# A change to a kernel

A Trainium2 kernel in raw Bass. Each change is traced through the code before it is run; then its result is given, and at the end why.

## The inputs

From the reference program:

~~~python
D_MODEL = 1024
BATCH = 1
SEQ = 256
DEPTH = 2
DEC_BATCH = 8
DEC_SEQ = 8
PAST_LEN = 2048
PAGE_SIZE = 128
N_META = 16
GDN_HEADS = 4
GDN_DK = 128
GDN_DV = 128
GDN_QK_W = GDN_HEADS * GDN_DK
GDN_V_W = GDN_HEADS * GDN_DV
GDN_CONV = 4
GDN_CONV_CH = 2 * GDN_QK_W + GDN_V_W
CHUNK = 64
SC_CH = D_MODEL - GDN_V_W
SC_CONV = 3
D_FF = 2816
NORM_EPS = 1e-6
L2_EPS = 1e-6
OFF_Q = 0
OFF_K = OFF_Q + GDN_QK_W
OFF_V = OFF_K + GDN_QK_W
OFF_Z = OFF_V + GDN_V_W
OFF_BETA = OFF_Z + GDN_V_W
OFF_A = OFF_BETA + GDN_HEADS
OFF_B = OFF_A + GDN_HEADS
OFF_C = OFF_B + SC_CH
OFF_H = OFF_C + SC_CH
PROJ_W = OFF_H + SC_CH
kernel_name = "hymba_gdn_shortconv_macaron_step"
_drawn_inputs = setup_inputs
def setup_inputs(seed: int = 0) -> dict:
    key = jax.random.key(seed)
    ks = jax.random.split(key, 20)
    nrm = jax.random.normal
    dt = jnp.exp(jax.random.uniform(ks[9], (DEPTH, GDN_HEADS), minval=math.log(1e-3), maxval=math.log(1e-1)))
    return {
        "x_prompt": nrm(ks[0], (BATCH, SEQ, D_MODEL), jnp.float32),
        "x_sample": nrm(ks[1], (DEC_BATCH, DEC_SEQ, D_MODEL), jnp.float32),
        "state_gdn": 0.1 * nrm(ks[2], (DEPTH, DEC_BATCH, GDN_HEADS, GDN_DK, GDN_DV), jnp.float32),
        "cache_gdn_conv": nrm(ks[3], (DEPTH, DEC_BATCH, GDN_CONV - 1, GDN_CONV_CH), jnp.float32),
        "cache_sconv": nrm(ks[4], (DEPTH, DEC_BATCH, SC_CONV - 1, SC_CH), jnp.float32),
        "meta_tokens": nrm(ks[5], (N_META, D_MODEL), jnp.float32),
        "w_in": nrm(ks[6], (DEPTH, D_MODEL, PROJ_W), jnp.float32) * D_MODEL ** -0.5,
        "w_out": nrm(ks[7], (DEPTH, D_MODEL, D_MODEL), jnp.float32) * D_MODEL ** -0.5,
        "conv_gdn": nrm(ks[8], (DEPTH, GDN_CONV, GDN_CONV_CH), jnp.float32) * GDN_CONV ** -0.5,
        "conv_sc": nrm(ks[10], (DEPTH, SC_CONV, SC_CH), jnp.float32) * SC_CONV ** -0.5,
        "a_log": jnp.log(jax.random.uniform(ks[11], (DEPTH, GDN_HEADS), minval=1.0, maxval=16.0)),
        "dt_bias": dt + jnp.log(-jnp.expm1(-dt)),
        "gdn_norm": 1.0 + 0.01 * nrm(ks[12], (DEPTH, GDN_DV), jnp.float32),
        "norm_gains": 1.0 + 0.01 * nrm(ks[13], (DEPTH, 6, D_MODEL), jnp.float32),
        "ffn1_gate": nrm(ks[14], (DEPTH, D_MODEL, D_FF), jnp.float32) * D_MODEL ** -0.5,
        "ffn1_up": nrm(ks[15], (DEPTH, D_MODEL, D_FF), jnp.float32) * D_MODEL ** -0.5,
        "ffn1_down": nrm(ks[16], (DEPTH, D_FF, D_MODEL), jnp.float32) * D_FF ** -0.5,
        "ffn2_gate": nrm(ks[17], (DEPTH, D_MODEL, D_FF), jnp.float32) * D_MODEL ** -0.5,
        "ffn2_up": nrm(ks[18], (DEPTH, D_MODEL, D_FF), jnp.float32) * D_MODEL ** -0.5,
        "ffn2_down": nrm(ks[19], (DEPTH, D_FF, D_MODEL), jnp.float32) * D_FF ** -0.5,
    }
def setup_inputs(seed=0):
    import zlib
    import numpy as np
    out = dict(_drawn_inputs(seed))
    spreads = {}
    factors = {}
    for name, (base, spread) in spreads.items():
        noise = np.random.default_rng([zlib.crc32(name.encode()), seed]).standard_normal(out[name].shape)
        drawn = base * np.exp(spread * noise) if base else spread * noise
        out[name] = jnp.asarray(drawn.astype(out[name].dtype))
    for name, factor in factors.items():
        out[name] = (out[name] * factor).astype(out[name].dtype)
    return out
~~~

## The kernel

This version passes the check below. Parts that the changes do not touch are left out, as marked.

~~~python
import itertools
from contextlib import ExitStack
import numpy as np
import concourse.bass as bass
from concourse import mybir
F32 = mybir.dt.float32
F32R = mybir.dt.float32r
ALU = mybir.AluOpType
ACT = mybir.ActivationFunctionType
P = 128
DEPTH = 2
D_MODEL = 1024
KT = D_MODEL // P
HEADS = 4
N_PROMPT, N_META = 256, 16
SEQS, SEQ_T = 8, 8
N_SAMPLE = SEQS * SEQ_T
T = N_PROMPT + N_SAMPLE + N_META
TT = 3
TP = TT * P
C_TILE = 2
# ... lines 22 to 25 left out
QKV_T = 12
# ... lines 27 to 37 left out
AT_IN = N_UP + N_DOWN
AT_OUT = AT_IN + N_IN
# ... lines 40 to 45 stand in the diff
PR_DOWN = (N_UP, PR_UP[1] + N_UP)
PR_IN = N_UP + N_DOWN
PR_OUT = PR_IN + 2 * N_IN
# ... lines 49 to 64 stand in the diff
READS = 2 * HEADS
# ... lines 66 to 81 left out
def delta_stages():
    after = {("kst",): [(("vt", C_TILE), LAG)]}
    for n, t in enumerate(ORDER):
        levels = LEVELS[t]
        after["vt", t] = []
        after["unit", t] = []
# ... lines 88 to 105 stand in the diff
        after["o_inv", t] = [(("o_cols", t), LAG)]
        after["rob", t] = [(("o_inv", t), 1)]
# ... lines 108 to 114 stand in the diff
        after["val_lo", half] = [(("val_hi", half), 1)]
        after["val_twin", half] = [(("val_lo", half), 1)]
    pairs = [(h, half) for half in range(2) for h in range(HEADS)]
    for k, (h, half) in enumerate(pairs):
# ... lines 119 to 154 left out
    for i, at in conv_at.items():
# ... lines 156 to 168 left out
        at = (TILE_OF["z", n] + 1 - first) * PARTS
# ... lines 170 to 184 left out
    after = delta_stages()
    followers = {name: [] for name in after}
    for name, before in after.items():
# ... lines 188 to 197 left out
    at = {}
    def fill(now):
        chosen, products = [], 0
# ... lines 201 to 233 left out
    for step in mixer_steps():
        if step[0] in EVACUATED_BY and step != ("o", C_TILE):
# ... lines 236 to 241 left out
    def __init__(self, sem, per_layer=0, by=1):
        self.sem, self.per, self.by = sem, per_layer, by
    def at(self, n, layer=0):
        return (layer * self.per + n + 1) * self.by
class Chain:
    def __init__(self, engine, sem):
        self.engine, self.sem, self.n = engine, sem, 0
    def step(self, ins):
        ins.then_inc(self.sem, 1)
        self.n += 1
        self.engine.wait_ge(self.sem, self.n)
def decoder_trunk(nc, io):
    ctx = ExitStack()
    with ctx:
# ... lines 256 to 264 left out
        def sb(name, shape, dt=F32):
            return place(name, shape, dt, region(size(shape)))
        def stack(at, *specs):
            out = []
            for name, shape, dt in specs:
                out.append(place(name, shape, dt, at))
                at += (size(shape) + 31) // 32 * 32
            return out, at
# ... lines 273 to 285 left out
        EPSC = sb("EPSC", [P, 2])
        HIST_G = sb("HIST_G", [P, DEPTH, QKV_T, SEQS, G_HIST])
# ... lines 288 to 293 stand in the diff
        sq_at = region(3 * TP * 4)
        (SQX0, SQX1, ACCY), sq_end = stack(sq_at, ("SQX0", [P, TP], F32), ("SQX1", [P, TP], F32), ("ACCY", [P, TP], F32))
# ... lines 296 to 307 left out
        SEQ_EL = sb("SEQ_EL", [P, HEADS, SEQS + 1])
        SEQ_GB = sb("SEQ_GB", [P, HEADS, SEQS + 1])
# ... lines 310 to 316 stand in the diff
        (QKV, UEXT, ZS, BY, QKM), at = stack(
            at, ("QKV", [P, QKV_T, TP], F32), ("UEXT", [P, 4, S_LEN], F32), ("ZS", [P, HEADS, T], F32),
# ... lines 319 to 324 stand in the diff
        SQ8 = place("SQ8", [P, KT, T], F32, at - size([P, KT, T]))
# ... lines 326 to 329 left out
        (VS, CV0, CV1, RB2), at = stack(g_at, ("VS", [P, TT, HEADS, P], F32), ("CV0", [P, G_LEN], F32),
                                   ("CV1", [P, G_LEN], F32), ("RB2", [P, T], F32))
# ... lines 332 to 337 left out
        (DA, EGB, KST), at = stack(y_at, ("DA", [P, TT, HEADS, P], F32), ("EGB", [P, HEADS, P], F32),
                                   ("KST", [P, HEADS, P], F32))
# ... lines 340 to 342 left out
        KSP, VSP = [KSP0, KSP1], [VSP0, VSP1]
# ... lines 344 to 350 stand in the diff
        def sig(name, per, by=1):
            return Signal(ctx.enter_context(nc.semaphore(name)), per, by)
        def sem(name):
            return ctx.enter_context(nc.semaphore(name))
        in_x = [sem(f"in_x{m}") for m in range(KT)]
        in_par, in_masks, in_hist, in_gate = sem("in_par"), sem("in_masks"), sem("in_hist"), sem("in_gate")
# ... lines 357 to 359 left out
        raw_in = [[sig(f"raw_in{i}_{half}", 0, 16) for half in range(2)] for i in range(SLOTS)]
# ... lines 361 to 367 stand in the diff
        x_cols, x_root, x_inv, x_rows, x_rb = (sig(n, 3) for n in ("x_cols", "x_root", "x_inv", "x_rows", "x_rb"))
# ... lines 369 to 373 left out
        tap0, conv_done = sig("tap0", QKV_T + 4), sig("conv_done", QKV_T)
# ... lines 375 to 380 left out
        new_hist, qk_hist = sig("new_hist", 2), sig("qk_hist", 1)
        key_norm, seq_copied = sig("key_norm", 1), sig("seq_copied", 1)
        small = sig("small", 1 + TT)
        to_act, to_dve = sig("to_act", 3 + TT), sig("to_dve", 1 + TT)
# ... lines 385 to 391 stand in the diff
        seq_spread = sig("seq_spread", 2 * HEADS)
        key_hi, key_lo, key_twin = sig("key_hi", 2), sig("key_lo", 2), sig("key_twin", 2)
        val_hi, val_lo, val_twin = sig("val_hi", 2), sig("val_lo", 2), sig("val_twin", 2)
        o_inv, o_full = sig("o_inv", TT), sig("o_full", TT)
# ... lines 396 to 398 left out
        def mask(name, width=P):
            return MK[:, MASKS.index(name), 0:width]
        def heads_of(ap):
            return ap.unsqueeze(1).to_broadcast([P, HEADS, P])
# ... lines 403 to 408 left out
        def bank(i):
# ... lines 410 to 425 stand in the diff
        GCOL = CUM[:, 24:36].rearrange("p (t h) -> p t h", t=TT)
# ... lines 427 to 431 left out
        Y_ROWS, X_ROWS = PS[:, 7, 0:TP], PS[:, 6, 0:TP]
# ... lines 433 to 452 left out
        STEPS = mixer_steps()
# ... lines 454 to 456 left out
        NTH = {step: sum(other[0] == step[0] for other in STEPS[:n]) for n, step in enumerate(STEPS)}
        SEQ_NAMES = [name for name in GROUP_ORDER if name[0] == "sn"]
        SEQ_BUF = [SB0, SB1]
        def quad(n):
            return slice(n * QUAD, (n + 1) * QUAD)
# ... lines 462 to 468 stand in the diff
            chunks = [n % CHUNKS for n in range(slot_of(layer, c), layer * CHUNKS + c, SLOTS)]
# ... lines 470 to 484 left out
        def hidden(buf, c, n):
# ... lines 486 to 492 stand in the diff
                    if at <= c < at + N_UP:
# ... lines 494 to 498 left out
            def load_half(layer, c, half):
                slot, cols = slot_of(layer, c), piece(c, half)
                sp.dma_start(RAW[slot][:, cols], source(layer, c)[:, cols]).then_inc(raw_in[slot][half].sem, 16)
# ... lines 502 to 508 stand in the diff
                sp.dma_start(X[:, m, :], io["x"][:, m, :]).then_inc(in_x[m], 16)
            sp.dma_start(PAR_ALL[:, :, :], io["par"]).then_inc(in_par, 16)
# ... lines 511 to 518 left out
            sp.dma_start(MK[:, 0:2, :], io["masks"][:, 0:2, :]).then_inc(in_ones, 16)
            load(0, 2)
            for layer in range(DEPTH):
                for c in range(CHUNKS):
# ... lines 523 to 528 stand in the diff
                        sp.dma_start(HIST_G[:, :, :, :, :], io["hist_g"]).then_inc(in_hist, 16)
                        sp.dma_start(HIST_S[:, :, :, :, :], io["hist_s"]).then_inc(in_hist, 16)
                        sp.dma_start(GATE_P[:, :, :, :], io["gate_p"].partition_broadcast(P)).then_inc(in_gate, 16)
                    if c == 4 and layer > 0:
                        sp.wait_ge(w8_lo.sem, w8_lo.at(0, layer - 1))
                        sp.dma_start(W8R[:, :], io["w_8"][layer]).then_inc(w8_in.sem, 16)
                    if c == 8:
                        if layer > 0:
                            sp.wait_ge(states_out.sem, states_out.at(1, layer - 1))
                        sp.dma_start(SEQ_S[:, :, :, :], io["states"][layer]).then_inc(states_in.sem, 16)
                    if (layer, c) >= (0, SLOTS):
                        load(layer, c)
            for g in range(KT // 2):
                sp.wait_ge(y_done.sem, y_done.at(g))
# ... lines 543 to 549 stand in the diff
            for buf in (*SQX, *SQY, ACCX):
# ... lines 551 to 553 left out
            for layer in range(DEPTH):
# ... lines 555 to 567 left out
                for step in STEPS:
                    what, t = step[0], step[-1]
                    if what == "evac" and TILES[t][0] == "qkv":
                        n = TILES[t][1]
                        pool.wait_ge(proj_read.sem, proj_read.at(t, layer))
                        pool.tensor_copy(NEW_G[:, n, 0, :], EXT[:, n, G_SEQ0 - G_HIST:G_SEQ0])
# ... lines 574 to 579 stand in the diff
                            pool.dma_start(io["new_g"][layer], NEW_G[:, :, :, :]).then_inc(hist_out.sem, 16)
                    elif what == "evac" and TILES[t][0] == "h":
# ... lines 582 to 585 left out
                        if n == 3:
                            ins.then_inc(new_hist.sem, 1)
                            pool.wait_ge(new_hist.sem, new_hist.at(1, layer))
                            pool.dma_start(io["new_s"][layer], NEW_S[:, :, :, :]).then_inc(hist_out.sem, 16)
                pool.wait_ge(evac["dve"].sem, evac["dve"].at(LEFT_PSUM["st", 1][1], layer))
                pool.dma_start(io["state_p"][layer], PR_S[:, :, :]).then_inc(states_out.sem, 16)
                pool.wait_ge(evac["dve"].sem, evac["dve"].at(LEFT_PSUM[SEQ_NAMES[-1]][1], layer))
# ... lines 593 to 599 stand in the diff
                if layer == DEPTH:
                    return
                slot, cols = slot_of(layer, c), piece(c, half)
                act.wait_ge(*landed(layer, c, half))
                act.activation(WH[slot][:, cols], RAW[slot][:, cols], ACT.Copy).then_inc(split_hi.sem, 1)
# ... lines 605 to 705 left out
            def evacuated(ins):
                ins.then_inc(evac["act"].sem, 1)
            def group(name, layer):
                act.wait_ge(filled.sem, filled.at(GROUP_INDEX[name], layer))
                return heads_bank(name)
# ... lines 711 to 715 left out
            def mixer(layer):
                act.preload_act_table(ACT.Exp)
                for step in STEPS:
# ... lines 719 to 751 left out
                    elif what == "gb":
                        act.wait_ge(dd_raw.sem, dd_raw.at(NTH[step], layer))
                        act.activation(DA[:, t, :, :], DA[:, t, :, :], ACT.Exp).then_inc(dd_exp.sem, 1)
                        evacuated(act.activation(QKM[:, t, :, :], heads_bank(step), ACT.Exp))
                    elif what == "vt":
                        act.wait_ge(key_norm.sem, key_norm.at(0, layer))
# ... lines 758 to 768 stand in the diff
                        for q in sorted(KEY_HI[t], key=lambda q: q != t):
                            ins = act.activation(KSP[t][quad(q), :, :], KTL[quad(t), C_TILE, :, :], ACT.Copy)
                        ins.then_inc(key_hi.sem, 1)
                    elif what == "key_twin":
                        act.wait_ge(key_lo.sem, key_lo.at(NTH["key_lo", t], layer))
                        one, two = KEY_LO[t]
# ... lines 775 to 782 left out
                        act.wait_ge(val_lo.sem, val_lo.at(NTH["val_lo", t], layer))
# ... lines 784 to 837 left out
            for layer in range(DEPTH):
                ffn(layer, 0)
                act.wait_ge(w8_in.sem, w8_in.at(0, layer))
                if layer > 0:
                    act.wait_ge(small.sem, small.at(0, layer - 1))
                act.activation(W8X[:, :, 0:2 * HEADS], W8R[:, :].rearrange("p (k c) -> p k c", k=KT),
                               ACT.Copy).then_inc(w8_hi.sem, 1)
                boundary(layer, 0)
                mixer(layer)
                boundary(layer, 1)
# ... lines 848 to 854 stand in the diff
                if layer == DEPTH:
                    return
                slot, cols = slot_of(layer, c), piece(c, half)
                dve.wait_ge(split_hi.sem, split_hi.at(PIECE[c] + half, layer))
                dve.tensor_tensor(WL[slot][:, cols], RAW[slot][:, cols], WH[slot][:, cols].bitcast(F32),
                                  ALU.subtract).then_inc(split_lo.sem, 1)
# ... lines 861 to 1002 left out
            def group(name, layer):
                dve.wait_ge(filled.sem, filled.at(GROUP_INDEX[name], layer))
                return heads_bank(name)
            def evacuated(ins):
                ins.then_inc(evac["dve"].sem, 1)
# ... lines 1008 to 1011 left out
            def mixer(layer):
                for step in STEPS:
# ... lines 1014 to 1078 left out
                    elif what == "unit":
# ... lines 1080 to 1119 stand in the diff
                        ks = group(step, layer)
# ... lines 1121 to 1138 left out
                        dve.wait_ge(key_hi.sem, key_hi.at(NTH["key_hi", t], layer))
# ... lines 1140 to 1142 left out
                        dve.wait_ge(val_hi.sem, val_hi.at(NTH["val_hi", t], layer))
# ... lines 1144 to 1150 left out
                        dve.wait_ge(val_twin.sem, val_twin.at(NTH["val_twin", half], layer))
# ... lines 1152 to 1225 left out
            for layer in range(DEPTH):
                ffn(layer, 0)
                dve.wait_ge(w8_hi.sem, w8_hi.at(0, layer))
                dve.tensor_tensor(W8X[:, :, 2 * HEADS:], W8R[:, :].rearrange("p (k c) -> p k c", k=KT),
                                  W8X[:, :, 0:2 * HEADS].bitcast(F32), ALU.subtract).then_inc(w8_lo.sem, 1)
                boundary(layer, 0)
                mixer(layer)
                boundary(layer, 1)
# ... lines 1234 to 1240 stand in the diff
                pe.matmul(out, wh, xl, start=False, stop=False)
# ... lines 1242 to 1245 left out
            def split(layer, c, half):
                pe.wait_ge(split_lo.sem, split_lo.at(PIECE[c] + half, layer))
# ... lines 1248 to 1308 left out
            def ffn(layer, s):
# ... lines 1310 to 1328 left out
                def down_tile(m):
                    for half in range(2):
# ... lines 1331 to 1335 left out
                        for q in range(DH):
                            f = half * DH + q
                            if m == 0:
# ... lines 1339 to 1347 stand in the diff
                    pe.matmul(Y_COLS[:, t:t + 1], ACCY[:, tcols(t)], mask("ones", 1), start=(t == 0), stop=False)
                pe.wait_ge(y_sq.sem, y_sq.at(j * KT + KT - 1, layer))
                for t in range(TT):
# ... lines 1351 to 1358 stand in the diff
            def bank_free(name, layer):
                index = GROUP_INDEX[name]
                if index >= 3:
                    evacuated(GROUP_ORDER[index - 3], layer)
                if index == 2:
                    pe.wait_ge(proj_read.sem, proj_read.at(4, layer))
            def per_head_products(name, layer, lhsT, rhs, transpose=False):
                bank_free(name, layer)
                out = heads_bank(name)
                for h in range(HEADS):
                    if transpose:
                        ins = pe.transpose(out[:, h, :], lhsT(h), mask("ident"))
                    else:
                        ins = pe.matmul(out[:, h, :], lhsT(h), rhs(h), start=True, stop=True)
                ins.then_inc(filled.sem, 1)
# ... lines 1374 to 1377 left out
            def mixer(layer):
# ... lines 1379 to 1385 stand in the diff
                        entry(layer, 1, AT_IN, T, True)
                    elif what == "part":
                        _, i, part = step
# ... lines 1389 to 1445 left out
                    elif what == "x":
                        _, t, m = step
                        if m == 2:
# ... lines 1449 to 1477 stand in the diff
                        h, half = t // 2, t % 2
                        if t == 0:
                            pe.wait_ge(states_in.sem, states_in.at(0, layer))
                            pe.wait_ge(proj_read.sem, proj_read.at(3, layer))
                            pe.wait_ge(q_decayed.sem, q_decayed.at(ORDER.index(C_TILE), layer))
                        for s in range(half * SEQS // 2, (half + 1) * SEQS // 2):
                            own = slice(s * SEQ_T, (s + 1) * SEQ_T)
                            cols = slice(N_PROMPT + s * SEQ_T, N_PROMPT + (s + 1) * SEQ_T)
# ... lines 1486 to 1504 left out
                    elif what == "ks":
                        evacuated(("st", ORDER[ORDER.index(t) - 1]), layer)
# ... lines 1507 to 1514 stand in the diff
                        part = slice(META_AT, META_AT + N_META) if t == C_TILE else slice(0, P)
                        per_head_products(step, layer, lambda h: KTL[part, t, h, :], lambda h: NVP[part, t, h, :])
                    elif what == "o" and t != C_TILE:
                        evacuated(("nv", t), layer)
                        pe.wait_ge(q_decayed.sem, q_decayed.at(ORDER.index(t), layer))
# ... lines 1520 to 1526 left out
                    elif what == "sn":
                        _, h, half = step
                        pe.wait_ge(key_twin.sem, key_twin.at(NTH["key_twin", half], layer))
# ... lines 1530 to 1544 left out
                        pe.wait_ge(o_inv.sem, o_inv.at(NTH["o_inv", t], layer))
# ... lines 1546 to 1580 left out
def constants():
    at = np.arange(P)
    chunk = np.where(at < N_SAMPLE, at // SEQ_T, np.where(at < META_AT + N_META, SEQS, SEQS + 1))
    row, col = at[:, None], at[None, :]
    same = chunk[:, None] == chunk[None, :]
    found = {
        "ident": row == col, "ones": row >= 0, "incl_full": row <= col, "incl_seq": (row <= col) & same,
# ... lines 1588 to 1594 stand in the diff
        found[f"bar_{name}"] = np.where(found[f"incl_{name}"], 0.0, BARRED)
# ... lines 1596 to 1602 stand in the diff
def layout(a):
# ... lines 1604 to 1609 left out
    def pairs(w):
# ... lines 1611 to 1621 left out
    order = [first_of[kind] + n for kind, n in TILES]
# ... lines 1623 to 1634 stand in the diff
    }
# ... lines 1636 to 1639 left out
def kernel(**inputs):
# ... lines 1641 to 1643 left out
    arrays, io = {}, {}
    for name, a in layout({k: np.asarray(v) for k, v in inputs.items()}).items():
        arrays[f"in_{name}"] = np.ascontiguousarray(a)
        io[name] = nc.dram_tensor(f"in_{name}", a.shape, F32, kind="ExternalInput").ap()
    for name, shape in OUTS.items():
        io[name] = nc.dram_tensor(f"out_{name}", shape, F32, kind="ExternalOutput").ap()
# ... lines 1650 to 1658 left out
~~~

## The check

Each version is built for the chip and then run in the instruction-level simulator with its race detector on. The run must end, and the outputs must be finite and agree with the reference within bounds. A version can fail by a data race, a semaphore race, a deadlock, NaN or inf, wrong values, a read of memory that it has not written, or a refusal by the build. The simulator fills memory that was never written with NaN and refuses most reads of bytes that still belong to an earlier tile.

## Change 1, to the kernel above

~~~diff
--- before.py
+++ after.py
@@ -40,6 +40,7 @@
 CHUNKS = 2 * (N_UP + N_DOWN) + N_IN + N_OUT
 FIRST_CHUNK = (AT_UP[0], AT_IN, AT_UP[1])
 LAST_CHUNK = (AT_IN - 1, AT_UP[1] - 1, CHUNKS - 1)
+LAST_BUT_ONE = (LAST_CHUNK[0] - 1, LAST_CHUNK[2] - 1)
 SLOTS = 3
 OUT_BANK = [2, 0, 1, 3]
 PR_UP = (0, N_UP + N_DOWN + 2 * N_IN + 2 * N_OUT)
@@ -49,16 +50,15 @@
 PRODUCTS = 2 * (N_UP + N_DOWN) + 2 * N_IN + 2 * N_OUT
 C_GAIN, C_CG, C_CS, C_GN = 0, 48, 96, 108
 N_PAR = 109
-MASKS = ["ident", "ones", "incl_full", "incl_seq", "same_seq", "pair",
-         "lv2", "lv4", "lv8", "lv8_meta", "lv16", "lv32", "lv64",
-         "bar_full", "bar_seq"]
+MASKS = ["ident", "ones", "incl_full", "incl_seq", "same_seq", "bar_full", "bar_seq"]
+SMALL_MASKS = ["pair", "ident", "lv2", "lv4", "lv8", "lv8_meta", "lv16"]
 LEVELS = {0: [2, 4, 8, 16, 32, 64], 1: [2, 4, 8, 16, 32, 64], 2: [2, 4, 8]}
 ORDER = [2, 0, 1]
 PARTS = 3
 PART_KT = [(0, 3), (3, 6), (6, KT)]
 LAG = 2
 PER_SLOT = 2
-NO_PRODUCTS = ("unit", "nt", "o_inv", "o_low", "spread", "key_hi", "key_lo", "key_twin", "val_hi", "val_lo", "val_twin", "mirror")
+NO_PRODUCTS = ("unit", "nt", "o_inv", "o_low", "spread", "key_hi", "key_lo", "key_twin", "val_hi", "val_lo", "val_twin", "mirror", "place")
 SQUARE = 32
 BEHIND = ("rob", "o_inv", "o_low")
 QUAD = 32
@@ -88,18 +88,23 @@
         after["nt", t] = [(("unit", t), 1)]
         for m in levels:
             after["x", t, m] = [(("nt", t), 1) if m == 2 else (("y", t, m // 2), LAG)]
-            if m < levels[-1]:
-                after["y", t, m] = [(("x", t, m), LAG)]
+            if m == SQUARE:
+                after["place", t] = [(("mirror", t, m // 2), 1)]
+            if m == 2 * SQUARE:
+                after["x", t, m].append((("place", t), 1))
+                after["yt", t, m] = [(("x", t, m), LAG)]
+                continue
+            after["y", t, m] = [(("x", t, m), LAG)]
+            if m > 2:
+                after["y", t, m].append((("mirror", t, m // 2), 1))
+            if m < SQUARE:
                 after["mirror", t, m] = [(("y", t, m), 1)]
-            else:
-                after["yt", t, m] = [(("x", t, m), LAG)]
-            if m > 2:
-                after["yt" if m == levels[-1] else "y", t, m].append((("mirror", t, m // 2), 1))
-        after["kt", t] = [(("x", t, levels[-1]), 1)]
+        inverse = ("mirror", t, levels[-1]) if t == C_TILE else ("yt", t, levels[-1])
+        after["kt", t] = [(inverse, 1)] if t == C_TILE else [(("x", t, levels[-1]), 1)]
         if n > 0:
             after["ks", t] = [(("st", ORDER[n - 1]), LAG), (("vt", t), LAG)]
         read = ("ks", t) if n > 0 else ("kst",)
-        after["nv", t] = [(("yt", t, levels[-1]), LAG), (read, LAG), (("vt", t), LAG)]
+        after["nv", t] = [(inverse, LAG), (read, LAG), (("vt", t), LAG)]
         after["o", t] = [(("nv", t), LAG), (("kt", t), LAG)]
         after["st", t] = [(("o", t), 0), (("kt", t), LAG)]
         after["o_cols", t] = [(("o", t), LAG)]
@@ -108,7 +113,7 @@
         after["o_low", t] = [(("rob", t), 1)]
     after["st", C_TILE] = [(("nv", C_TILE), LAG), (("kt", C_TILE), LAG)]
     for half in range(2):
-        after["key_hi", half] = [(("kt", C_TILE), 1), (("kst",) if half else ("yt", C_TILE, LEVELS[C_TILE][-1]), LAG)]
+        after["key_hi", half] = [(("kt", C_TILE), 1), (("kst",) if half else ("y", C_TILE, LEVELS[C_TILE][-1]), LAG)]
         after["key_lo", half] = [(("key_hi", half), 1)]
         after["key_twin", half] = [(("key_lo", half), 1)]
         after["val_hi", half] = [(("nv", C_TILE), 1)]
@@ -288,6 +293,7 @@
         HIST_S = sb("HIST_S", [P, DEPTH, 4, SEQS, S_HIST])
         GATE_P = sb("GATE_P", [P, DEPTH, 2, HEADS])
         MK = sb("MK", [P, len(MASKS), P])
+        SMK = sb("SMK", [P, len(SMALL_MASKS), SQUARE])
         IND = sb("IND", [P, SEQS + 1])
         IND4 = sb("IND4", [P, SEQS // 2])
         RB = sb("RB", [P, T])
@@ -310,7 +316,8 @@
         SSQ = sb("SSQ", [P, TT, 2 * HEADS])
         h_at = region(2 * FT * T * 4)
         (HH, HL), h_end = stack(h_at, ("HH", [P, FT, T], F32R), ("HL", [P, FT, T], F32R))
-        (NI, MI), e_end = stack(h_at, ("NI", [P, TT, HEADS, P], F32), ("MI", [P, TT, HEADS, P], F32))
+        (KTL, MI, _), e_end = stack(h_at, ("KTL", [P, TT, HEADS, P], F32), ("MI", [P, C_TILE, HEADS, P], F32),
+                                    ("VSPARE", [P, HEADS, P], F32))
         (EXT,), at = stack(e_end - size([P, 2 * HEADS, G_LEN]), ("EXT", [P, QKV_T, G_LEN], F32))
         (OH, _, OL), _ = stack(at, ("OH", [P, HEADS, TP], F32R), ("OV", [P, HEADS, TP], F32),
                                   ("OL", [P, HEADS, TP], F32R))
@@ -319,6 +326,14 @@
             ("BY", [P, 4, T], F32), ("QKM", [P, TT, HEADS, P], F32))
         assert at <= h_end, (at - h_at, h_end - h_at)
         per_tile = size([P, HEADS, P])
+        NB, MB, N64 = [], [], []
+        for t in range(TT):
+            home = h_at + (TT + C_TILE if t == C_TILE else t) * per_tile
+            (nb, mb, n64), _ = stack(home, (f"NB{t}", [P, HEADS, SQUARE], F32), (f"MB{t}", [P, HEADS, SQUARE], F32),
+                                     (f"N64_{t}", [2 * SQUARE, HEADS, 2 * SQUARE], F32))
+            NB.append(nb)
+            MB.append(mb)
+            N64.append(n64)
         SB0 = place("SB0", [P, HEADS, P], F32R, at - (TT - C_TILE) * per_tile)
         SB1 = place("SB1", [P, HEADS, P], F32R, sq_at)
         VSP0 = place("VSP0", [P, HEADS, P], F32R, h_at + (TT + C_TILE) * per_tile)
@@ -344,7 +359,7 @@
         assert at <= y_end
         assert cursor[0] <= nc.sbuf_usable_end, (cursor[0], nc.sbuf_usable_end)
         XB = {0: XM0[:, :, :], 1: XM1[:, :, :], 2: EGB[:, :, :]}
-        NVP, KTL = DA, NI
+        NVP = DA
         PS = ctx.enter_context(nc.psum_tensor("PS", [P, 8, 512], F32))
         GROUP_ORDER, LEFT_PSUM, N_EVAC = delta_groups()
         GROUP_INDEX = {name: n for n, name in enumerate(GROUP_ORDER)}
@@ -361,7 +376,7 @@
         w8_in, states_in = sig("w8_in", 1, 16), sig("states_in", 1, 16)
         w8_hi, w8_lo = sig("w8_hi", 1), sig("w8_lo", 1)
         split_hi, split_lo = sig("split_hi", PIECE[-1]), sig("split_lo", PIECE[-1])
-        products = sig("products", PRODUCTS)
+        products, first_cols = sig("products", PRODUCTS), sig("first_cols", 2)
         x_hi, x_lo, x_sq, x_new = (sig(n, 3 * KT) for n in ("x_hi", "x_lo", "x_sq", "x_new"))
         y_copied, y_sq, y_scaled = (sig(n, 3 * KT) for n in ("y_copied", "y_sq", "y_scaled"))
         x_acc, y_acc = sig("x_acc", 3), sig("y_acc", 3 * (KT - 1))
@@ -385,7 +400,8 @@
         gate_g = sig("gate_g", 1)
         dd_raw, dd_exp = sig("dd_raw", TT), sig("dd_exp", TT)
         pair_set, turned = sig("pair_set", TT), sig("turned", TT)
-        mirrored = sig("mirrored", sum(len(levels) - 1 for levels in LEVELS.values()))
+        mirrored = sig("mirrored", sum(m < SQUARE for levels in LEVELS.values() for m in levels))
+        inverse_blank, placed = sig("inverse_blank", 1), sig("placed", C_TILE)
         filled = sig("filled", len(GROUP_ORDER))
         evac = {"dve": sig("evac_dve", N_EVAC["dve"]), "act": sig("evac_act", N_EVAC["act"])}
         kst_zero = sig("kst_zero", 1)
@@ -410,16 +426,18 @@
             return PS[:, i, :]
         def heads_bank(name):
             return PS[:, 5 + GROUP_INDEX[name] % 3, :].rearrange("p (h n) -> p h n", h=HEADS)
-        def by_blocks(ap, m):
-            return ap.rearrange("p h (b m) -> p h b m", m=m)
+        def small_mask(name):
+            return SMK[:, SMALL_MASKS.index(name), :]
+        def block(b):
+            return slice(b * SQUARE, (b + 1) * SQUARE)
+        def small_bank(name, n):
+            return heads_bank(name)[:, :, 0:n]
+        def even(ap, m):
+            return ap.rearrange("p h (b two m) -> p h b two m", two=2, m=m)[:, :, :, 0, :]
         def half_bank(name, m):
-            return by_blocks(heads_bank(name)[:, :, 0:P // 2], m)
+            return small_bank(name, SQUARE // 2).rearrange("p h (b m) -> p h b m", m=m)
         def flat(ap):
             return ap.rearrange("p h n -> p (h n)")
-        def blocks(ap, m, parity):
-            if len(ap.shape) == 2:
-                return ap.rearrange("p (b two m) -> p b two m", two=2, m=m)[:, :, parity, :]
-            return ap.rearrange("p h (b two m) -> p h b two m", two=2, m=m)[:, :, :, parity, :]
         GATE_ROWS = PS[0:4 * HEADS, 5 + GROUP_INDEX["gate_rows",] % 3, 0:T]
         P16 = PS[:, 4, 0:48].rearrange("p (t c) -> p t c", t=TT)
         CUM = PS[:, 5 + GROUP_INDEX["cum",] % 3, :]
@@ -462,7 +480,7 @@
         KEY_HI, KEY_LO = [(0, 1), (0, 1)], [(2, 3), (2, 3)]
         VAL_HI, VAL_LO = [(0, 2), (1, 3)], [(1, 3), (0, 2)]
         SILUS = [TILES[step[1]] for step in STEPS if step[0] == "silu"]
-        block = ctx.enter_context(nc.Block())
+        program = ctx.enter_context(nc.Block())
         def slot_of(layer, c):
             return (layer * CHUNKS + c) % SLOTS
         def loads_before(layer, c, half):
@@ -486,7 +504,7 @@
             return buf[:, c, 0:n]
         def seqs(ap):
             return ap.rearrange("p (s t) -> p s t", s=SEQS)
-        @block.sync
+        @program.sync
         def _(sp):
             def source(layer, c):
                 for s, at in enumerate(AT_UP):
@@ -502,7 +520,13 @@
             def load(layer, c):
                 if (layer, c) >= (0, SLOTS):
                     old = ahead(layer, c, -SLOTS) if c >= SLOTS else (layer - 1, c - SLOTS + CHUNKS)
+                    if old[1] in LAST_BUT_ONE:
+                        sp.wait_ge(first_cols.sem, first_cols.at(LAST_BUT_ONE.index(old[1]), old[0]))
+                        load_half(layer, c, 0)
                     sp.wait_ge(products.sem, products.at(end_of_chunk(old[1]), old[0]))
+                    if old[1] in LAST_BUT_ONE:
+                        load_half(layer, c, 1)
+                        return
                 for half in halves(c):
                     load_half(layer, c, half)
             def load_x(m):
@@ -523,6 +547,7 @@
                     if (layer, c) == (0, 4):
                         sp.dma_start(W8R[:, :], io["w_8"][0]).then_inc(w8_in.sem, 16)
                         sp.dma_start(MK[:, 2:, :], io["masks"][:, 2:, :]).then_inc(in_masks, 16)
+                        sp.dma_start(SMK[:, :, :], io["small_masks"]).then_inc(in_masks, 16)
                         sp.dma_start(IND[:, :], io["ind"]).then_inc(in_masks, 16)
                         sp.dma_start(IND4[:, :], io["ind4"]).then_inc(in_masks, 16)
                     if (layer, c) == (0, 6):
@@ -543,7 +568,7 @@
                 own = slice(2 * g, 2 * g + 2)
                 sp.dma_start(io["y"][:, own, :], X[:, own, 0:N_PROMPT + N_SAMPLE]).then_inc(out_sem, 16)
             sp.wait_ge(out_sem, 16 * KT // 2)
-        @block.gpsimd
+        @program.gpsimd
         def _(pool):
             for buf in (XH, XL):
                 pool.memset(buf[:, :, T:TP].bitcast(F32), 0.0)
@@ -574,6 +599,11 @@
                         ins = pool.tensor_copy(NEW_G[:, n, 1:, :], seqs(EXT[:, n, G_SEQ0:])[:, :, SEQ_T:])
                         if n == 2 * HEADS - 1:
                             ins.then_inc(qk_hist.sem, 1)
+                            pool.wait_ge(conv_done.sem, conv_done.at(n, layer))
+                            pool.memset(MI[:, :, :, :], 0.0)
+                            for home in N64[0:C_TILE]:
+                                ins = pool.memset(home[:, :, :], 0.0)
+                            ins.then_inc(inverse_blank.sem, 1)
                         if n == QKV_T - 1:
                             ins.then_inc(new_hist.sem, 1)
                             pool.wait_ge(new_hist.sem, new_hist.at(0, layer))
@@ -593,7 +623,7 @@
                 pool.dma_start(io["state_s"][layer], SEQ_S[:, :, :, :]).then_inc(states_out.sem, 16)
             pool.wait_ge(states_out.sem, states_out.at(1, DEPTH - 1))
             pool.wait_ge(hist_out.sem, hist_out.at(1, DEPTH - 1))
-        @block.scalar
+        @program.scalar
         def _(act):
             ch = Chain(act, chain_act)
             def split_high(layer, c, half):
@@ -758,11 +788,20 @@
                         scaled_copy(VS[:, t, :, :], step, layer, NK[:, t, :])
                     elif what == "kt":
                         act.wait_ge(evac["act"].sem, evac["act"].at(LEFT_PSUM["cum",][1], layer))
-                        act.wait_ge(mirrored.sem, mirrored.at(NTH["mirror", t, LEVELS[t][-2]], layer))
+                        if t != C_TILE:
+                            act.wait_ge(filled.sem, filled.at(GROUP_INDEX["x", t, LEVELS[t][-1]], layer))
                         scaled_copy(KTL[:, t, :, :], step, layer, KTS[:, t, :])
+                    elif what == "place":
+                        act.wait_ge(inverse_blank.sem, inverse_blank.at(0, layer))
+                        act.wait_ge(mirrored.sem, mirrored.at(NTH["mirror", t, SQUARE // 2], layer))
+                        for b in range(2):
+                            act.activation(N64[t][block(b), :, block(b)], NB[t][block(b), :, :], ACT.Copy)
+                        for b in (3, 2, 1, 0):
+                            ins = act.activation(MI[block(b), t, :, block(b)], MB[t][block(b), :, :], ACT.Copy)
+                        ins.then_inc(placed.sem, 1)
                     elif what == "key_hi":
                         if t == 0:
-                            act.wait_ge(filled.sem, filled.at(GROUP_INDEX["yt", C_TILE, LEVELS[C_TILE][-1]], layer))
+                            act.wait_ge(filled.sem, filled.at(GROUP_INDEX["y", C_TILE, LEVELS[C_TILE][-1]], layer))
                         else:
                             act.wait_ge(filled.sem, filled.at(GROUP_INDEX["kst",], layer))
                         act.wait_ge(evac["act"].sem, evac["act"].at(LEFT_PSUM["kt", C_TILE][1], layer))
@@ -848,7 +887,7 @@
                 act.wait_ge(new_hist.sem, new_hist.at(1, layer))
                 ffn(layer, 1)
                 boundary(layer, 2)
-        @block.vector
+        @program.vector
         def _(dve):
             ch = Chain(dve, chain_dve)
             def split_low(layer, c, half):
@@ -1080,40 +1119,47 @@
                         if NTH[step] == 0:
                             dve.wait_ge(qk_hist.sem, qk_hist.at(0, layer))
                         own(("kk", t), layer)
-                        ch.step(dve.tensor_tensor(MI[:, t, :, :], DA[:, t, :, :], heads_of(mask("pair")), ALU.mult))
-                        dve.tensor_tensor(MI[:, t, :, :], heads_of(mask("ident")), MI[:, t, :, :],
-                                          ALU.subtract).then_inc(pair_set.sem, 1)
+                        for b in range(P // SQUARE):
+                            pairs = small_mask("pair")[block(b), :].unsqueeze(1).to_broadcast([SQUARE, HEADS, SQUARE])
+                            ins = dve.tensor_tensor(MB[t][block(b), :, :], DA[block(b), t, :, block(b)], pairs, ALU.mult)
+                        ch.step(ins)
+                        ident = small_mask("ident").unsqueeze(1).to_broadcast([P, HEADS, SQUARE])
+                        dve.tensor_tensor(MB[t][:, :, :], ident, MB[t][:, :, :], ALU.subtract).then_inc(pair_set.sem, 1)
                     elif what == "nt":
                         dve.wait_ge(pair_set.sem, pair_set.at(NTH["unit", t], layer))
-                        dve.transpose(flat(NI[:, t, :, :]), flat(MI[:, t, :, :])).then_inc(turned.sem, 1)
+                        dve.transpose(flat(NB[t][:, :, :]), flat(MB[t][:, :, :])).then_inc(turned.sem, 1)
                     elif what == "mirror":
                         _, t, m = step
                         own(("y", t, m), layer)
-                        if m < SQUARE:
-                            ins = dve.transpose(flat(MI[:, t, :, :]), flat(NI[:, t, :, :]))
-                        else:
-                            for low in range(0, P, 2 * SQUARE):
-                                top, bottom = slice(low, low + SQUARE), slice(low + SQUARE, low + 2 * SQUARE)
-                                ins = dve.transpose(MI[top, t, :, bottom], NI[bottom, t, :, top])
-                        ins.then_inc(mirrored.sem, 1)
+                        dve.transpose(flat(MB[t][:, :, :]), flat(NB[t][:, :, :])).then_inc(mirrored.sem, 1)
                     elif what == "x":
                         _, t, m = step
                         group(step, layer)
-                        name = "lv8_meta" if t == C_TILE and m == 8 else f"lv{m}"
-                        if m == LEVELS[t][-1]:
-                            evacuated(dve.tensor_tensor(XB[t], heads_bank(step), heads_of(mask(name)), ALU.mult))
+                        if m == 2 * SQUARE:
+                            evacuated(dve.tensor_copy(XB[t][m:P, :, 0:m], heads_bank(step)[m:P, :, 0:m]))
+                        elif m == SQUARE:
+                            for b in (1, 3):
+                                ins = dve.tensor_copy(XB[t][block(b), :, 0:m], small_bank(step, m)[block(b), :, :])
+                            evacuated(ins)
                         else:
-                            low = blocks(mask(name), m, 0).unsqueeze(1).to_broadcast([P, HEADS, P // (2 * m), m])
-                            evacuated(dve.tensor_tensor(by_blocks(XB[t][:, :, 0:P // 2], m), half_bank(step, m), low, ALU.mult))
+                            name = "lv8_meta" if t == C_TILE and m == 8 else f"lv{m}"
+                            low = small_mask(name)[:, 0:SQUARE // 2].unsqueeze(1).to_broadcast([P, HEADS, SQUARE // 2])
+                            evacuated(dve.tensor_tensor(XB[t][:, :, 0:SQUARE // 2], small_bank(step, SQUARE // 2), low, ALU.mult))
                     elif what == "y":
                         _, t, m = step
-                        even = blocks(NI[:, t, :, :], m, 0)
                         group(step, layer)
-                        evacuated(dve.tensor_tensor(even, even, half_bank(step, m), ALU.subtract))
+                        if m == SQUARE:
+                            dve.wait_ge(inverse_blank.sem, inverse_blank.at(0, layer))
+                            out = small_bank(step, m)
+                            dve.tensor_scalar(N64[t][block(1), :, block(0)], out[block(1), :, :], -1.0, None, ALU.mult)
+                            dve.tensor_scalar(MI[block(2), t, :, block(3)], out[block(2), :, :], -1.0, None, ALU.mult)
+                            evacuated(dve.tensor_scalar(MI[block(0), t, :, block(1)], out[block(0), :, :], -1.0, None, ALU.mult))
+                        else:
+                            evacuated(dve.tensor_tensor(even(NB[t][:, :, :], m), even(NB[t][:, :, :], m), half_bank(step, m),
+                                                        ALU.subtract))
                     elif what == "yt":
                         _, t, m = step
-                        odd = blocks(MI[:, t, :, :], m, 1)
-                        evacuated(dve.tensor_tensor(odd, odd, blocks(group(step, layer), m, 1), ALU.subtract))
+                        evacuated(dve.tensor_scalar(MI[0:m, t, :, m:P], group(step, layer)[0:m, :, 0:m], -1.0, None, ALU.mult))
                     elif what in ("kst", "ks"):
                         t = C_TILE if what == "kst" else t
                         act_group(("vt", t), layer)
@@ -1234,7 +1280,7 @@
                 dve.wait_ge(new_hist.sem, new_hist.at(1, layer))
                 ffn(layer, 1)
                 boundary(layer, 2)
-        @block.tensor
+        @program.tensor
         def _(pe):
             def three(out, wh, wl, xh, xl, first, last):
                 pe.matmul(out, wh, xh, start=first, stop=False)
@@ -1339,9 +1385,14 @@
                                 pe.wait_ge(h_lo.sem, h_lo.at(s * FT + f, layer))
                             ins = three(PS[:, down_bank(m), 0:n], *block_of(layer, AT_DOWN[s] + 2 * m + half, q), HH[:, f, 0:n], HL[:, f, 0:n],
                                         f == 0, f == FT - 1)
+                            if (m, half, q) == (KT - 1, 0, KT - 1):
+                                ins.then_inc(first_cols.sem, 1)
                         ins.then_inc(products.sem, 1)
                 for m in range(KT):
                     down_tile(m)
+            def keep_busy(n):
+                for _ in range(n):
+                    pe.matmul(PS[:, 6, 0:P], mask("ident"), mask("ident"), start=True, stop=True)
             def out_norm(layer, j):
                 pe.wait_ge(y_acc.sem, y_acc.at(j * (KT - 1) + KT - 2, layer))
                 for t in range(TT):
@@ -1351,8 +1402,13 @@
                     ins = pe.matmul(Y_COLS[:, t:t + 1], SQY[(KT - 1) % 2][:, tcols(t)], mask("ones", 1), start=False,
                                     stop=(t == TT - 1))
                 ins.then_inc(y_cols.sem, 1)
+                last = (layer, j) == (DEPTH - 1, 2)
+                if not last:
+                    keep_busy(2 if j == 1 else 4)
                 pe.wait_ge(y_inv.sem, y_inv.at(j, layer))
                 rows(RC[:, 1, :], Y_ROWS).then_inc(y_rows.sem, 1)
+                if not last:
+                    keep_busy(7)
             def evacuated(name, layer):
                 engine, count = LEFT_PSUM[name]
                 pe.wait_ge(evac[engine].sem, evac[engine].at(count, layer))
@@ -1379,7 +1435,7 @@
                 def mirror_made(t, m):
                     pe.wait_ge(mirrored.sem, mirrored.at(NTH["mirror", t, m], layer))
                 if layer == 0:
-                    pe.wait_ge(in_masks, 48)
+                    pe.wait_ge(in_masks, 64)
                 for step in STEPS:
                     what, t = step[0], step[-1]
                     if what == "entry":
@@ -1449,29 +1505,48 @@
                             pe.wait_ge(turned.sem, turned.at(NTH["nt", t], layer))
                         else:
                             evacuated(("y", t, m // 2), layer)
-                        if m == LEVELS[t][-1]:
-                            per_head_products(step, layer, lambda h: DA[:, t, h, :], lambda h: NI[:, t, h, :])
-                        else:
-                            bank_free(step, layer)
-                            for h in range(HEADS):
-                                ins = pe.matmul(half_bank(step, m)[:, h, :, :], DA[:, t, h, :], blocks(NI[:, t, h, :], m, 0),
-                                                start=True, stop=True)
-                            ins.then_inc(filled.sem, 1)
+                        if m == 2 * SQUARE:
+                            pe.wait_ge(placed.sem, placed.at(NTH["place", t], layer))
+                        bank_free(step, layer)
+                        out = heads_bank(step)
+                        for h in range(HEADS):
+                            if m == 2 * SQUARE:
+                                ins = pe.matmul(out[m:P, h, 0:m], DA[0:m, t, h, m:P], N64[t][:, h, :], start=True, stop=True)
+                            elif m == SQUARE:
+                                for b in (0, 2):
+                                    ins = pe.matmul(out[block(b + 1), h, 0:m], DA[block(b), t, h, block(b + 1)],
+                                                    NB[t][block(b), h, :], start=True, stop=True)
+                            else:
+                                for b in range(P // SQUARE):
+                                    ins = pe.matmul(half_bank(step, m)[block(b), h, :, :], DA[block(b), t, h, block(b)],
+                                                    even(NB[t][block(b), :, :], m)[:, h, :, :], start=True, stop=True)
+                        ins.then_inc(filled.sem, 1)
                     elif what == "y":
-                        evacuated(("x", *step[1:]), layer)
-                        t = step[1]
-                        if step[2] > 2:
-                            mirror_made(t, step[2] // 2)
+                        _, t, m = step
+                        evacuated(("x", t, m), layer)
+                        if m > 2:
+                            mirror_made(t, m // 2)
+                        bank_free(step, layer)
+                        out = heads_bank(step)
+                        for h in range(HEADS):
+                            if m == SQUARE:
+                                pe.matmul(out[block(1), h, 0:m], MB[t][block(1), h, :], XB[t][block(1), h, 0:m], start=True, stop=True)
+                                for b in (0, 2):
+                                    ins = pe.matmul(out[block(b), h, 0:m], XB[t][block(b + 1), h, 0:m], MB[t][block(b + 1), h, :],
+                                                    start=True, stop=True)
+                            else:
+                                for b in range(P // SQUARE):
+                                    ins = pe.matmul(out[block(b), h, 0:SQUARE // 2], MB[t][block(b), h, :],
+                                                    XB[t][block(b), h, 0:SQUARE // 2], start=True, stop=True)
+                        ins.then_inc(filled.sem, 1)
+                    elif what == "yt":
+                        _, t, m = step
+                        evacuated(("x", t, m), layer)
                         bank_free(step, layer)
                         for h in range(HEADS):
-                            ins = pe.matmul(heads_bank(step)[:, h, 0:P // 2], MI[:, t, h, :], XB[t][:, h, 0:P // 2],
+                            ins = pe.matmul(heads_bank(step)[0:m, h, 0:m], XB[t][m:P, h, 0:m], MI[m:P, t, h, m:P],
                                             start=True, stop=True)
                         ins.then_inc(filled.sem, 1)
-                    elif what == "yt":
-                        evacuated(("x", *step[1:]), layer)
-                        t = step[1]
-                        mirror_made(t, step[2] // 2)
-                        per_head_products(step, layer, lambda h: XB[t][:, h, :], lambda h: MI[:, t, h, :])
                     elif what == "kt":
                         per_head_products(step, layer, lambda h: kT(tcols(t))[:, h, :], None, transpose=True)
                     elif what == "read":
@@ -1507,8 +1582,17 @@
                         per_head_products(step, layer, lambda h: kT(tcols(t))[:, h, :], lambda h: PR_S[:, h, :])
                     elif what == "nv":
                         evacuated(("kst",) if t == C_TILE else ("ks", t), layer)
-                        evacuated(("yt", t, LEVELS[t][-1]), layer)
-                        per_head_products(step, layer, lambda h: MI[:, t, h, :], lambda h: VS[:, t, h, :])
+                        if t == C_TILE:
+                            mirror_made(t, LEVELS[t][-1])
+                            bank_free(step, layer)
+                            for h in range(HEADS):
+                                for b in range(P // SQUARE):
+                                    ins = pe.matmul(heads_bank(step)[block(b), h, :], MB[t][block(b), h, :], VS[block(b), t, h, :],
+                                                    start=True, stop=True)
+                            ins.then_inc(filled.sem, 1)
+                        else:
+                            evacuated(("yt", t, LEVELS[t][-1]), layer)
+                            per_head_products(step, layer, lambda h: MI[:, t, h, :], lambda h: VS[:, t, h, :])
                     elif what == "st":
                         evacuated(("nv", t), layer)
                         evacuated(("kt", t), layer)
@@ -1588,7 +1672,7 @@
         "same_seq": same,
         "pair": (row + 1 == col) & (row % 2 == 0),
     }
-    for m in (2, 4, 8, 16, 32, 64):
+    for m in (2, 4, 8, 16):
         found[f"lv{m}"] = (row // (2 * m) == col // (2 * m)) & (row // m % 2 == 1) & (col // m % 2 == 0)
     found["lv8_meta"] = found["lv8"] & (row >= META_AT)
     for name in ("full", "seq"):
@@ -1596,7 +1680,15 @@
     masks = np.stack([np.broadcast_to(found[name], (P, P)) for name in MASKS], axis=1).astype(np.float32)
     ind = (chunk[:, None] == np.arange(SEQS + 1)[None, :]).astype(np.float32)
     ind4 = (at[:, None] % QUAD // SEQ_T == np.arange(SEQS // 2)[None, :]).astype(np.float32)
-    return masks, ind, ind4
+    small = np.zeros((P, len(SMALL_MASKS), SQUARE), np.float32)
+    inside = at % SQUARE
+    for n, name in enumerate(SMALL_MASKS):
+        width = SQUARE if name in ("pair", "ident") else SQUARE // 2
+        m = 0 if width == SQUARE else int(name[2:].split("_")[0])
+        j = np.arange(width)
+        cols = j if width == SQUARE else j // m * 2 * m + j % m
+        small[:, n, 0:width] = found[name][row, at[:, None] - inside[:, None] + cols[None, :]]
+    return masks, small, ind, ind4
 def features_first(a):
     a = a.reshape(*a.shape[:-1], a.shape[-1] // P, P)
     return np.moveaxis(a, -1, 0)
@@ -1623,12 +1715,12 @@
     w_8 = w[:, :, gates_at:rest].reshape(L, KT, P, 8).transpose(0, 2, 1, 3).reshape(L, P, KT * 8)
     par = np.concatenate([a["norm_gains"].reshape(L, -1, P), a["conv_gdn"].reshape(L, -1, P),
                           a["conv_sc"].reshape(L, -1, P), a["gdn_norm"].reshape(L, 1, P)], axis=1)
-    masks, ind, ind4 = constants()
+    masks, small_masks, ind, ind4 = constants()
     hist_g = a["cache_gdn_conv"].reshape(L, SEQS, G_HIST, QKV_T, P).transpose(4, 0, 3, 1, 2)
     hist_s = a["cache_sconv"].reshape(L, SEQS, S_HIST, 4, P).transpose(4, 0, 3, 1, 2)
     return {
         "x": x, "par": par.transpose(2, 0, 1), "hist_g": hist_g, "hist_s": hist_s,
-        "gate_p": np.stack([a["a_log"], a["dt_bias"]], axis=1), "masks": masks, "ind": ind, "ind4": ind4,
+        "gate_p": np.stack([a["a_log"], a["dt_bias"]], axis=1), "masks": masks, "small_masks": small_masks, "ind": ind, "ind4": ind4,
         "w_up": np.stack(up, axis=1), "w_down": np.stack(down, axis=1), "w_in": pairs(tiles[:, order]),
         "w_8": w_8, "w_out": pairs(in_tiles(a["w_out"])),
         "states": a["state_gdn"].transpose(0, 3, 1, 2, 4),
~~~

### Trace

1. Hunks in order.
 - `LAST_BUT_ONE` and `first_cols` are new. The stage graph gains `place`, and tile 2 loses `yt`.
 - The masks become a short `MK` plus `SMK`. `KTL` gets its own tensor, `MI` keeps two tiles, and `NB`, `MB` and `N64` appear per tile.
 - `block` becomes a slice helper and the Block object becomes `program`.
 - `load` sends half 0 early, and a fourth masks DMA is added.
 - Pool blanks `MI` and `N64`. ACT gains `place` and new `kt` and `key_hi` waits.
 - DVE `unit`, `nt`, `mirror`, `x`, `y` and `yt` are rewritten. PE gets `first_cols`, `keep_busy`, blockwise `x`/`y`/`yt`/`nv`, and `in_masks` at 64. The host builds `small`.

2. Space. `MK` falls from 15*512 = 7680 to 3584 bytes. `SMK` adds 7*32*4 = 896. The total shrinks.

3. Layout at `h_at`. `per_tile` is 4*128*4 = 2048. `KTL` covers 0..6144, `MI` 6144..10240, `VSPARE` 10240..12288. `NB` is 512, `MB` 512, `N64` 4*64*4 = 1024: exactly 2048. The homes are 0, 2048 and (3+2)*2048 = 10240. `e_end` stays at 12288, so `EXT` does not move.

4. Does the early half load overwrite weights in use? For `c = AT_IN + 1` the old chunk is `AT_IN - 2`, the down chunk (m, half) = (7, 0). PE increments `first_cols` on its q = 7 product, after reading columns 0..1023. A two-tile projection chunk is 2*8*128 = 2048 columns, and its half 0 would be 0..1023; `piece` is left out, but that is the size the `KT - 1` test matches. ACT refills `WH` only after `landed`, and the PE read precedes it. q = 7 needed `split_lo`, so both readers of `RAW` in those columns are finished. Half 1 still waits for `products`. q runs to 10, so no matmul carries two increments.

5. Layer change. c = 1 takes old = (layer-1, CHUNKS-2), index 1, matching the second increment per layer. The last layer's increment has no waiter, which is harmless.

6. `in_masks`: four DMAs give 64, and PE waits for the full 64. DVE's use of `SMK` in `unit` follows `own(("kk", t), layer)`, a PE product after that wait. Other waits on this semaphore, if any, are in left-out lines.

7. Is the blanking safe against `EXT`? `EXT` channels 0..7 end at 12288 and overlap both memset targets. Pool itself has copied the q and k histories, and `pool.wait_ge(conv_done.sem, conv_done.at(n, layer))` with n = 7 waits for eight convolutions. The channel order lies in unseen lines, though `qk_hist` already relies on n = 7 coming last of q and k. Channels 8..11 lie after `e_end`. Later partial writers wait for `inverse_blank`: ACT in `place`, DVE in y32. The FFN reusing the area follows `new_hist`, which is later on Pool.

8. Small levels. At m = 2, block b, `x` computes `DA[b,b].T @ even(NB)`, giving 16 columns. The mask column is j//m*2m + j%m, the same selection as `even`. `y` forms `MB.T @ XB`, and DVE subtracts it from even columns. The vector transpose works in 32x32 blocks, and each head is exactly 32 wide, so `MB` is the per-head transpose. At m = 16 `even` has one block. Shapes agree.

9. m = 32. With X = A21*N1 at blocks 1 and 3, PE writes N2*X into block 1 and X.T*N2.T into blocks 0 and 2. DVE negates these into `N64[1,0]`, `MI[0,1]` and `MI[2,3]`. Partitions match on both sides. No unwritten PSUM is read: `x` copies only blocks 1 and 3.

10. m = 64. `x` uses `DA[0:64, 64:128]` and `N64`, with output on 64:128. `yt` uses `XB[64:128]` and `MI[64:128, 64:128]`, with output on 0:64, stored into `MI[0:64, 64:128]`. PE waits for both `placed` and the y32 evacuation. `N64` block (0,1) and the lower blocks of `MI` are zero from Pool. Signs agree with the block inverse.

11. Can concurrent small tiles collide in PSUM? The Trainium skill's PSUM page reports that writes from different row tiles of one tiling mode to one bank and quadrant collide. Small levels pair row tile b with quadrant b. x32 pairs row 0 with quadrant 1 and row 2 with 3. y32 uses row 1 for quadrants 0 and 1, row 3 for 2. No quadrant gets two row tiles within a step. That page also quotes a stricter vendor warning per bank, while its measured rule is bank times quadrant. Each product has start=True with no open group, so cleared bits harm nothing.

12. `kt` on tiles 0 and 1 overwrites `NB`, `MB` and `N64`. ACT waits for x64 filled. PE's reads of `MB` (y32) and `N64` (x64) are then complete, and so are `place`'s earlier reads of `NB` and `MB` on ACT, since PE waits for `placed` before x64. DVE's y32 write was evacuated before x64. For tile 2, `KTL[2]` no longer aliases its working buffers. Its PE transpose follows y8, hence `turned` and `qk_hist`, so `EXT` is free.

13. Tile 2's `MB` shares bytes with `VSP0`. `val_hi` follows nv, whose PE read of `MB` is finished before nv can be evacuated. nv waits for mirror 8, which exists because 8 < 32. `key_hi` now waits for y8, the last PE reader of `XB[2]`.

14. Counts: `mirrored` is 4+4+3 = 11, `placed` 2. In `unit` four DVE writes precede one chained increment on the last. The queue is FIFO, and the subtract waits for it.

15. Deadlock? `place` waits for mirror 16, scheduled one step ahead. `kt` waits for x64, already earlier on PE. Pool waits for convolutions that need nothing later from it. No cycle is visible.

16. `keep_busy` writes bank 6, columns 0..127. `ident` is in the first mask load. Earlier readers of `X_ROWS` and of mixer groups precede `y_acc` and `y_sq` in their queues. Later bank-6 writes come from PE itself. `Y_COLS` is defined in a left-out line; were it in bank 6, the reader of `y_cols` would collide. No printed line shows that.

17. Removed helpers `blocks` and `by_blocks` have no printed use left, and all five decorators are renamed.

18. Forecast: a pass. The riskiest new accesses are the Pool memsets over `EXT`, closed by the `conv_done` wait, and `keep_busy` in bank 6, closed by the `y_sq` wait apart from the unseen place of `Y_COLS`.

Verdict before the run: it passes the check (chance of passing: 77 in 100).

### Result

The version failed with a data race.

~~~text
RaceCondition: Single-core race (core 0)
WRITE(MI_98) without proper synchronization with prior op READ(EXT_100) which is Pool instruction #40, but this WRITE is only synchronized with Pool instructions through #31.
Prior Instruction I-722 :  PL TensorCopy out=[dt.float32@NEW_G_87_set+84:[[324, 128], [1, 24]]] in=[dt.float32@EXT_100_set+1372:[[4356, 128], [11, 8], [1, 3]]] 
Current Instruction I-736 :  PL Memset wait:S[conv_done]>=8 out=[dt.float32@MI_98_set:[[1024, 128], [1, 1024]]] mode=Const constant=0 
~~~

## Trying a fix

The message pairs two Pool instructions. The READ is the second `NEW_G` copy of channel 3: 4356/12 = 363 elements per channel, and 1372 = 3*363 + 283; 84 = 3*27 + 3 agrees. `EXT` starts at 12288 - 8*1452 = 672, so channel 3 spans bytes 5028 to 6480 and crosses `MI`, which starts at 6144. The change's `pool.memset(MI[:, :, :, :], 0.0)` overwrites that tail. Its wait, conv_done>=8, orders the convolutions' reads; of Pool's own it proves only those through #31, and the copy is #40. Trace step 7 took Pool's program order for completion. The repair must supply completion of the q and k copies whose bytes the memsets overwrite. `qk_hist`, raised by the n = 7 copy, carries that and already guards DVE's writes in `unit`. One wait before the memsets covers both `N64` blanks too.

~~~diff
--- before.py
+++ after.py
@@ -600,4 +600,5 @@
                         if n == 2 * HEADS - 1:
                             ins.then_inc(qk_hist.sem, 1)
+                            pool.wait_ge(qk_hist.sem, qk_hist.at(0, layer))
                             pool.wait_ge(conv_done.sem, conv_done.at(n, layer))
                             pool.memset(MI[:, :, :, :], 0.0)
~~~

Pool waits for the increment on its own latest copy, as it already does with `new_hist` before sending `NEW_G`, so channels 0 to 7 are read before any memset starts. No count or space changes, and the increment precedes the wait, so no deadlock arises. The remaining risk is a second fault behind the first: the unseen order of convolutions, the blockwise products, or `keep_busy` in bank 6. Those looked sound where printed. Chance of passing: 82 in 100.

The patched version passed the check.

The run confirms that the wait closes the reported race and that no second fault hid behind it; the patched version was not run on a chip. The patch cures the fault for the check and keeps the whole change. That this copy comes last of q and k rests on left-out lines. No other printed place needs mending.

## Why change 1 failed

The check's rule, from the message: program order on Pool alone does not order a write after an earlier read of the same bytes. Before the change Pool had no memset over this area in the mixer, and DVE waited for `qk_hist` before its first write there.

By the GPSIMD page of the Trainium skill and the start-partition rule, the cores already keep this order: the `EXT` reads and all three memsets start at partition 0, so each core overwrites only partitions whose copies it did itself, earlier.

On a chip. Only the checker objects to this; by the code and the pages no harm to the result on a chip follows (not run).

The trace in hindsight. Step 7 went wrong. It found the byte overlap correctly and noted that "Pool itself has copied the q and k histories", but it took queue order for completion and never asked which wait covers Pool's own reads of `EXT`.

The printed code showed the habit: before `pool.dma_start(io["new_s"][layer], ...)` Pool waits on its own `new_hist`, while `qk_hist` is incremented directly above the new code with no Pool wait.

Step 18 named the right memsets but closed them with the wrong wait. The patched version puts the missing one beside it.

To carry over. When a change adds a Pool write over bytes that earlier Pool instructions read under another tensor's name, list those reads and find either a wait that passes only after they have completed, on Pool's own completion semaphore or through another engine that has waited for it, or an explicit drain on Pool between them and the write. A wait for another engine's readers does not by itself cover them.
